# A change to a kernel

A Trainium2 kernel in Tile. Each change is traced through the code before it is run; then its result is given, and at the end why.

## The inputs

From the reference program:

~~~python
D_MODEL = 2048
BATCH = 1
SEQ = 256
DEPTH = 1
DA_HEADS = 4
DA_HD = 64
DA_W = DA_HEADS * 2 * DA_HD
SW_HEADS = 8
SW_KV = 2
SW_HD = 64
WINDOW = 128
SW_QW = SW_HEADS * SW_HD
SW_KW = SW_KV * SW_HD
MB_HEADS = 8
MB_HD = 64
MB_W = MB_HEADS * MB_HD
MB_BLOCK = 256
MB_TOPK = 3
MB_CHUNK = 32
Q_BLOCK = 128
N_BUCKETS = 32
MAX_DIST = 128
N_ATT_HEADS = DA_HEADS + SW_HEADS + MB_HEADS
N_BRANCH = 3
IN_W = 3 * DA_W + SW_QW + 2 * SW_KW + 3 * MB_W + N_BRANCH * D_MODEL
D_FF = 5632
CONV_W = 3
EPS = 1e-6
DEPTH_2 = 2
N_MIXERS = 2
GRID_W = 64
N_META = 16
NORM_EPS = 1e-6
ATTN_HEADS = 16
ATTN_KV_HEADS = 8
ATTN_GROUP = ATTN_HEADS // ATTN_KV_HEADS
ATTN_HEAD_DIM = 128
ATTN_WIDTH = ATTN_HEADS * ATTN_HEAD_DIM
ATTN_KV_WIDTH = ATTN_KV_HEADS * ATTN_HEAD_DIM
ATTN_IN = 2 * ATTN_WIDTH + 2 * ATTN_KV_WIDTH
ROPE_THETA = 10000.0
ROPE_AXIS_DIM = ATTN_HEAD_DIM // 2
GLA_HEADS = 4
GLA_KEY_DIM = D_MODEL // 2
GLA_VALUE_DIM = D_MODEL
GLA_HEAD_K = GLA_KEY_DIM // GLA_HEADS
def setup_inputs(seed=0):
    out = dict(first_inputs(seed))
    for name, value in second_inputs(seed + 1).items():
        if name != "x":
            out[name + "_2"] = value
    return out
def setup_inputs(seed=0):
    import zlib
    import numpy as np
    out = dict(_drawn_inputs(seed))
    spreads = {}
    factors = {'sinks': 4.641,
     'post_ffn_g': 3.465,
     'post_norm_2': 3.469,
     'attn_q_norm_2': 8.0,
     'attn_k_norm_2': 8.0,
     'gla_gk_bias_2': 2.671,
     'gla_o_norm_2': 6.124}
    for name, (base, spread) in spreads.items():
        noise = np.random.default_rng([zlib.crc32(name.encode()), seed]).standard_normal(out[name].shape)
        drawn = base * np.exp(spread * noise) if base else spread * noise
        out[name] = __import__('jax').numpy.asarray(drawn.astype(out[name].dtype))
    for name, factor in factors.items():
        out[name] = (out[name] * factor).astype(out[name].dtype)
    return out
~~~

## The kernel

This version passes the check below. Parts that the changes do not touch are left out, as marked.

~~~python
import math
from contextlib import ExitStack
import numpy as np
import concourse.bass as bass
import concourse.tile as tile
from concourse import mybir
F32 = mybir.dt.float32
F32R = mybir.dt.float32r
AF = mybir.ActivationFunctionType
ALU = mybir.AluOpType
AX = mybir.AxisListType
PSUM = bass.MemoryType.PSUM
DRAM = bass.MemoryType.DRAM
P = 128
D = 2048
S = 256
NM = 16
T2 = S + NM
DFF = 5632
EPS = 1e-6
NEG = -1e30
NT1 = [(0, 128), (128, 128)]
NT2 = [(0, 128), (128, 128), (256, 16)]
_COLS = [
# ... lines 25 to 29 left out
COL = {}
# ... lines 31 to 34 left out
NCOL = _n
class Net:
    def __init__(self, tc, ctx, d, out):
        self.tc, self.nc, self.d, self.out = tc, tc.nc, d, out
        self.const = ctx.enter_context(tc.tile_pool(name="const", bufs=1))
        self.wp = ctx.enter_context(tc.tile_pool(name="wp", bufs=1))
        self.gp = ctx.enter_context(tc.tile_pool(name="gp", bufs=1))
        self.sm = ctx.enter_context(tc.tile_pool(name="sm", bufs=1))
        self.dr = ctx.enter_context(tc.tile_pool(name="dr", bufs=1, space=DRAM))
        self.alt = 0
    def grp(self, T, name, dt=F32, n=4):
        return self.gp.tile([P, n, T], dt, tag="g", bufs=NG, name=name)
    def mm(self, name):
        return self.ps.tile([P, 512], F32, tag="mm", bufs=self.n_mm, name=name)
    def ms(self, name):
        return self.ps.tile([P, 512], F32, tag="ms", bufs=self.n_ms, name=name)
    def small(self, shape, name, bufs=2, dt=F32):
        return self.sm.tile(shape, dt, tag=name, bufs=bufs, name=name)
    def temp(self, shape, name, bufs=2, dt=F32):
        return self.tmp.tile(shape, dt, tag=name, bufs=bufs, name=name)
    def col(self, name, i=0):
        c = COL[name] + i
        return self.cols[:, c:c + 1]
    def colb(self, name, i, n, T):
        c = COL[name] + i
        return self.cols[:, c:c + n, None].to_broadcast([P, n, T])
    def copy(self, out, in_):
        self.alt ^= 1
        if self.alt:
            self.nc.scalar.activation(out, in_, AF.Copy)
        else:
            self.nc.vector.tensor_copy(out, in_)
    def wquad(self, w, g, q, ncols=512, kc=4):
        nc = self.nc
        raw = self.wp.tile([P, 4, 512], F32, tag="raw", bufs=RAWB, name="raw")
        nc.sync.dma_start(raw[:, :kc, :ncols], w[g, q].rearrange("p (k c) -> p k c", c=ncols))
        parts = []
        for j in range(0, kc, 2):
            wh = self.wp.tile([P, 2, 512], F32R, tag="wh", bufs=HLB, name="wh")
            wl = self.wp.tile([P, 2, 512], F32R, tag="wl", bufs=HLB, name="wl")
            r = raw[:, j:j + 2, :ncols]
            nc.scalar.activation(wh[:, :, :ncols], r, AF.Copy)
            nc.vector.tensor_sub(wl[:, :, :ncols], r, wh[:, :, :ncols].bitcast(F32))
            for i in range(2):
                parts.append((wh[:, i, :ncols], wl[:, i, :ncols]))
        return parts
    def gemm(self, w, g, KQ, ah, al, T, ncols=512, t0=0, name="mm", kc=4):
        nc = self.nc
        nch = (ncols + P - 1) // P
        per = 2 if T == S else 1
        tiles = [self.mm(f"{name}{i}") for i in range((nch + per - 1) // per)]
        for q in range(KQ):
            for j, (wh, wl) in enumerate(self.wquad(w, g, q, ncols, kc)):
                h, l = ah[q][:, j, t0:t0 + T], al[q][:, j, t0:t0 + T]
                first, last = (q == 0 and j == 0), (q == KQ - 1 and j == kc - 1)
                for c in range(nch):
                    m = min(P, ncols - c * P)
                    o = tiles[c // per][:m, (c % per) * T:(c % per) * T + T]
                    end = last and (c % per == per - 1 or c == nch - 1)
                    cs = slice(c * P, c * P + m)
                    nc.tensor.matmul(o, wh[:, cs], h, start=first and c % per == 0, stop=False, skip_group_check=True)
                    nc.tensor.matmul(o, wh[:, cs], l, start=False, stop=False, skip_group_check=True)
                    nc.tensor.matmul(o, wl[:, cs], h, start=False, stop=end, skip_group_check=True)
        out = []
        for i, t in enumerate(tiles):
            n = min(per, nch - i * per)
            out.append((t[:, :n * T].rearrange("p (c t) -> p c t", t=T), i * per, n))
        return out
    def gemm_tok(self, w, g, KQ, ah, al, name="mt"):
        nc = self.nc
        tiles = [self.mm(f"{name}{i}") for i in range(2)]
        for q in range(KQ):
            for j, (wh, wl) in enumerate(self.wquad(w, g, q)):
                first, last = (q == 0 and j == 0), (q == KQ - 1 and j == 3)
                for t in range(2):
                    h, l = ah[q][:, j, t * P:t * P + P], al[q][:, j, t * P:t * P + P]
                    nc.tensor.matmul(tiles[t], h, wh, start=first, stop=False)
                    nc.tensor.matmul(tiles[t], l, wh, start=False, stop=False)
                    nc.tensor.matmul(tiles[t], h, wl, start=False, stop=last)
        return tiles
    def rcols(self, sq, toks, inv_d, name="rc"):
        return self.rcols_n([sq], toks, inv_d, name)
    def rcols_n(self, sqs, toks, inv_d, name):
        nc = self.nc
        n = len(toks)
        pc = self.ms("pc")
        c = self.small([P, 16], name + "c")
        if toks[-1][1] < P:
            nc.vector.memset(c[:, :n * len(sqs)], 1.0)
        for i, sq in enumerate(sqs):
            for j, (t0, m) in enumerate(toks):
                nc.tensor.matmul(pc[:m, i * n + j:i * n + j + 1], sq[:, t0:t0 + m], self.ones[:, 0:1], start=True, stop=True)
        pv = pc[:, :n * len(sqs)].rearrange("p (i j) -> p i j", j=n)
        cv = c[:, :n * len(sqs)].rearrange("p (i j) -> p i j", j=n)
        full = n if toks[-1][1] == P else n - 1
        nc.vector.tensor_scalar(cv[:, :, :full], pv[:, :, :full], inv_d, EPS, op0=ALU.mult, op1=ALU.add)
        if full < n:
            m = toks[-1][1]
            nc.vector.tensor_scalar(cv[:m, :, full:], pv[:m, :, full:], inv_d, EPS, op0=ALU.mult, op1=ALU.add)
        r = self.small([P, 16], name)
        nc.gpsimd.tensor_tensor(r[:, :n * len(sqs)], c[:, :n * len(sqs)], self.mhalf[:, :n * len(sqs)], op=ALU.pow)
        return r
    def bcast(self, r, i0, toks, out):
        for j, (t0, m) in enumerate(toks):
            self.nc.tensor.matmul(out[:, t0:t0 + m], r[:m, i0 + j:i0 + j + 1].to_broadcast([m, P]), self.ident[:m, :m],
                                  start=True, stop=True)
    def rrow(self, sq, T, inv_d, name):
        toks = NT1 if T == S else NT2
        r = self.rcols(sq, toks, inv_d)
        pb = self.ms("pb")
        self.bcast(r, 0, toks, pb)
        R = self.small([P, T2], name, bufs=1)
        self.nc.vector.tensor_copy(R[:, :T], pb[:, :T])
        return R[:, :T], r
    def split(self, x, gname, gi, hi, lo, T, n=4):
        nc = self.nc
        for i in range(n):
            g = self.col(gname, gi + i)
            nc.scalar.activation(hi[:, i, :], x[:, i, :], AF.Copy, scale=g)
            nc.vector.scalar_tensor_tensor(lo[:, i, :], x[:, i, :], g, hi[:, i, :].bitcast(F32), op0=ALU.mult, op1=ALU.subtract)
    def sumsq(self, acc, x, T, first, n=4):
        nc = self.nc
        sq = self.grp(T, "sq")
        nc.scalar.activation(sq[:, :n, :T], x, AF.Square)
        for i in range(n):
            if first and i == 0:
                nc.vector.tensor_copy(acc, sq[:, 0, :T])
            else:
                nc.vector.tensor_add(acc, acc, sq[:, i, :T])
    def out_norm(self, w, KQ, yh, yl, T, gname, name):
        nc = self.nc
        acc = self.small([P, T2], "acc", bufs=2)[:, :T]
        zs = []
        for g in range(4):
            z = self.grp(T, f"{name}z{g}")
            zs.append(z)
            for b, (pv, c0, n) in enumerate(self.gemm(w, g, KQ, yh, yl, T, name=name)):
                sq = self.small([P, 2, T2], "sqz", bufs=1)
                nc.scalar.activation(sq[:, :n, :T], pv, AF.Square)
                for i in range(n):
                    nc.vector.tensor_scalar(z[:, c0 + i, :], pv[:, i, :], self.col(gname, g * 4 + c0 + i), None, op0=ALU.mult)
                for i in range(n):
                    if g == 0 and c0 + i == 0:
                        nc.vector.tensor_copy(acc, sq[:, 0, :T])
                    else:
                        nc.vector.tensor_add(acc, acc, sq[:, i, :T])
        R, _ = self.rrow(acc, T, 1.0 / D, "Rz")
        return zs, R
    def resid(self, zs, R, xs, T, gname, name):
        nc = self.nc
        hs, ls = [], []
        acc = self.small([P, T2], "acc", bufs=2)
        for g in range(4):
            z, x = zs[g], xs[g]
            hi, lo = self.grp(x.shape[2], f"{name}h{g}", F32R), self.grp(x.shape[2], f"{name}l{g}", F32R)
            step = 1 if g == 0 else 4
            for i in range(0, 4, step):
                zz = z[:, i:i + step, :T]
                nc.vector.tensor_mul(zz, zz, R[:, None, :].to_broadcast([P, step, T]))
                nc.vector.tensor_add(x[:, i:i + step, :T], x[:, i:i + step, :T], zz)
                for k in range(i, i + step):
                    gc = self.col(gname, g * 4 + k)
                    nc.scalar.activation(hi[:, k, :], x[:, k, :], AF.Copy, scale=gc)
                    nc.vector.scalar_tensor_tensor(lo[:, k, :], x[:, k, :], gc, hi[:, k, :].bitcast(F32), op0=ALU.mult, op1=ALU.subtract)
            self.sumsq(acc[:, :x.shape[2]], x, x.shape[2], g == 0)
            hs.append(hi)
            ls.append(lo)
        Rn, rc = self.rrow(acc[:, :xs[0].shape[2]], xs[0].shape[2], 1.0 / D, "Rn")
        return hs, ls, Rn, rc
    def evac(self, out, pv, R, n, T, scale=None):
        Rb = R[:, None, :T].to_broadcast([P, n, T])
        if scale is None:
            self.nc.vector.tensor_mul(out, pv, Rb)
        else:
            self.nc.vector.scalar_tensor_tensor(out, pv, scale, Rb, op0=ALU.mult, op1=ALU.mult)
    def consts(self):
        nc, d = self.nc, self.d
        self.cols = self.const.tile([P, NCOL], F32, name="cols")
        nc.gpsimd.dma_start(self.cols, d["cols"])
        self.ident = self.const.tile([P, P], F32, name="ident")
        nc.gpsimd.dma_start(self.ident, d["ident"])
        self.ones = self.const.tile([P, 1], F32, name="ones")
        nc.vector.memset(self.ones, 1.0)
        self.mhalf = self.const.tile([P, 16], F32, name="mhalf")
        nc.vector.memset(self.mhalf, -0.5)
    def bias_rows(self):
        nc, d = self.nc, self.d
        W = 384
        tab = self.gp.tile([32, 20], F32, tag="g", bufs=NG, name="tab")
        oh = self.gp.tile([32, W], F32, tag="g", bufs=NG, name="oh")
        mk = self.gp.tile([20, W], F32, tag="g", bufs=NG, name="mk")
# ... lines 226 to 228 left out
        pb = self.ms("pbias")
        nc.tensor.matmul(pb[:20, :W], tab, oh, start=True, stop=True)
        nc.vector.tensor_add(mk, mk, pb[:20, :W])
        rows = self.dr.tile([20, W], F32, name="rows")
        nc.gpsimd.dma_start(rows, mk)
        skew = self.dr.tile([20, P * (W + 1)], F32, name="skew")
# ... lines 235 to 237 left out
    def bias_tile(self, h0):
        W = 384
        t = self.grp(S, f"bias{h0}")
        sk = self.skew[h0:h0 + 4, :P * W].rearrange("h (p w) -> p h w", w=W)[:, :, P - 1:P - 1 + S]
        self.nc.gpsimd.dma_start(t, sk)
        return t
    def softmax4(self, maps, sinks=None):
        nc = self.nc
        E = self.temp([P, 4, 384], "E", bufs=2)
# ... lines 247 to 274 left out
    def scaled(self, E, ri, i):
        for t, sl in ((0, slice(0, 256)), (1, slice(256, 384))):
            c = 2 * i + t
            self.nc.vector.tensor_scalar(E[:, i, sl], E[:, i, sl], ri[:, c:c + 1], None, op0=ALU.mult)
    def pv(self, pr, v, out):
        nc = self.nc
        pt = self.ms("pt")
        nc.tensor.transpose(pt[:, 0:128], pr[:, 256:384], self.ident)
        nc.tensor.transpose(pt[:, 128:256], pr[:, 0:128], self.ident)
        nc.tensor.transpose(pt[:, 256:384], pr[:, 128:256], self.ident)
        pts = self.temp([P, 384], "pts", bufs=2)
        self.copy(pts, pt[:, :384])
        nc.tensor.matmul(out[:, 0:256], v[:, 0, :], pts[:, 0:256], start=True, stop=False)
        nc.tensor.matmul(out[:, 128:256], v[:, 1, :], pts[:, 256:384], start=False, stop=True)
    def to_parts(self, x, name, T=S):
        hi, lo = self.grp(T, name + "h", F32R), self.grp(T, name + "l", F32R)
        return hi, lo
    def put_parts(self, x, hi, lo):
        self.nc.scalar.activation(hi, x, AF.Copy)
        self.nc.vector.tensor_sub(lo, x, hi.bitcast(F32))
    def block1_mix(self):
        nc, d = self.nc, self.d
        w_in = d["w_in"]
        xs, ah, al = [], [], []
        acc = self.small([P, T2], "acc", bufs=2)
# ... lines 300 to 309 left out
        R, rc = self.rrow(acc[:, :S], S, 1.0 / D, "Rn")
# ... lines 311 to 327 left out
        nc.gpsimd.dma_start(snk, d["sinks"].partition_broadcast(P))
        def proj(gi, name, scale=None, ncols=512):
            t = self.grp(S, name)
            for pv, c0, n in self.gemm(w_in, gi, 4, ah, al, S, name=name) if ncols == 512 else \
                    self.gemm(d["w_in_b"], 0, 4, ah, al, S, ncols=ncols, name=name):
                self.evac(t[:, c0:c0 + n, :], pv, R, n, S, scale)
            return t
        def proj_tok(gi, name):
            v = self.gp.tile([P, 2, 512], F32, tag="g", bufs=NG, name=name)
            for t, pt in enumerate(self.gemm_tok(w_in, gi, 4, ah, al, name)):
                nc.vector.tensor_scalar(v[:, t, :], pt, rc[:, t:t + 1], None, op0=ALU.mult)
            return v
# ... lines 340 to 387 left out
        vb = self.gp.tile([P, 2, P], F32, tag="g", bufs=NG, name="vb")
# ... lines 389 to 394 left out
        qc, kc, vc = proj(4, "qc", 0.125), proj(5, "kc"), proj_tok(6, "vc")
# ... lines 396 to 402 left out
        for b, (w_o, yh, yl) in enumerate(((d["w_oa"], yah, yal), (d["w_ob"], ybh, ybl), (d["w_oc"], ych, ycl))):
            for g in range(4):
# ... lines 405 to 413 left out
                for pv, c0, n in self.gemm(w_o, g, 1, [yh], [yl], S, name="wo"):
                    thv, mv = th[:, c0:c0 + n, :], mix[g][:, c0:c0 + n, :]
                    dst = mv if b == 0 else thv
                    nc.vector.scalar_tensor_tensor(dst, thv, 1.0, pv, op0=ALU.add, op1=ALU.mult)
                    if b:
                        nc.vector.tensor_add(mv, mv, thv)
        mh, ml = [], []
        for g in range(4):
            hi, lo = self.grp(S, f"mh{g}", F32R), self.grp(S, f"ml{g}", F32R)
            nc.scalar.activation(hi, mix[g], AF.Copy, scale=0.5)
            nc.vector.scalar_tensor_tensor(lo, mix[g], 0.5, hi.bitcast(F32), op0=ALU.mult, op1=ALU.subtract)
            mh.append(hi)
            ml.append(lo)
        dump(self, "mix", mh, ml)
        zs, Rz = self.out_norm(d["w_out"], 4, mh, ml, S, "post_mix_g", "wout")
        xs = []
        for g in range(4):
            x = self.grp(S, f"xr{g}")
            nc.gpsimd.dma_start(x, d["x"][:, 4 * g:4 * g + 4, :])
            xs.append(x)
        return zs, Rz, xs
    def stash(self, xs, name):
        t = self.dr.tile([P, 16, xs[0].shape[2]], F32, name=name)
        for g in range(4):
            self.nc.gpsimd.dma_start(t[:, 4 * g:4 * g + 4, :], xs[g])
        return t
    def unstash(self, t, name, meta=None):
        xs = []
        T = t.shape[2]
        for g in range(4):
            x = self.grp(T if meta is None else T2, f"{name}{g}")
            self.nc.gpsimd.dma_start(x[:, :, :T], t[:, 4 * g:4 * g + 4, :])
            if meta is not None:
                self.nc.gpsimd.dma_start(x[:, :, T:], meta[:, 4 * g:4 * g + 4, :])
            xs.append(x)
        return xs
    def ffn(self, zs, Rz, xs):
        nc, d = self.nc, self.d
        ah, al, R, _ = self.resid(zs, Rz, xs, S, "pre_ffn_g", "f")
        dump(self, "x1", xs)
        x1 = self.stash(xs, "x1")
        fh, fl = [], []
        def conv(gi, c_base, name):
            u = self.temp([P, 4, S + 2], "u")
            nc.vector.memset(u[:, :, 0:2], 0.0)
            t = self.temp([P, 4, S], "cv", bufs=3)
            for pv, c0, n in self.gemm(d["w_up"], gi, 4, ah, al, S, name=name):
                self.evac(u[:, c0:c0 + n, 2:], pv, R, n, S)
                for c in range(c0, c0 + n):
                    k = c_base + c
                    nc.vector.tensor_scalar(t[:, c, :], u[:, c, 2:], self.col("conv_w2", k), self.col("conv_b", k),
                                            op0=ALU.mult, op1=ALU.add)
                    nc.vector.scalar_tensor_tensor(t[:, c, :], u[:, c, 1:S + 1], self.col("conv_w1", k), t[:, c, :],
                                                   op0=ALU.mult, op1=ALU.add)
                    nc.vector.scalar_tensor_tensor(t[:, c, :], u[:, c, 0:S], self.col("conv_w0", k), t[:, c, :],
                                                   op0=ALU.mult, op1=ALU.add)
            return t
        for i in range(11):
            gt = conv(2 * i, 4 * i, "gt")
            nc.scalar.activation(gt, gt, AF.Gelu_apprx_tanh)
            vl = conv(2 * i + 1, 44 + 4 * i, "vl")
            nc.vector.tensor_mul(gt, gt, vl)
            hi, lo = self.grp(S, f"fh{i}", F32R), self.grp(S, f"fl{i}", F32R)
            self.put_parts(gt, hi, lo)
            fh.append(hi)
            fl.append(lo)
        dump(self, "act", fh, fl)
        zs, Rz = self.out_norm(d["w_down"], 11, fh, fl, S, "post_ffn_g", "wdn")
        return zs, Rz, self.unstash(x1, "x1r", d["meta"])
    def attn2(self, zs, Rz, xs):
        nc, d = self.nc, self.d
        ah, al, R, _ = self.resid(zs, Rz, xs, S, "pre_norm0", "a")
        dump(self, "h0", xs)
        h0 = self.stash(xs, "h0")
        w = d["attn_w_in"]
        rope = self.grp(T2, "rope", n=2)
        nc.gpsimd.dma_start(rope, d["rope"])
        tabs = {}
        for n in ("q", "k"):
            t = self.temp([P, 2, T2], "rope" + n, bufs=1)
            nc.vector.tensor_scalar(t[:, 0], rope[:, 0], self.col(n + "_norm"), None, op0=ALU.mult)
            nc.vector.tensor_scalar(t[:, 1], rope[:, 1], self.col(n + "_norm_s"), None, op0=ALU.mult)
            tabs[n] = t
        def proj(gi, name):
            t = self.grp(T2, name)
            for pv, c0, n in self.gemm(w, gi, 4, ah, al, T2, name=name):
                self.evac(t[:, c0:c0 + n, :], pv, R, n, T2)
            return t
        def rotated(x, n, name):
            sq = self.grp(T2, name + "sq")
            nc.scalar.activation(sq, x, AF.Square)
            rot = self.grp(T2, name + "rot")
            for a, b in ((0, 32), (32, 0), (64, 96), (96, 64)):
                nc.gpsimd.dma_start(rot[a:a + 32], x[b:b + 32])
            t = tabs[n]
            nc.vector.tensor_mul(rot, rot, t[:, None, 1, :].to_broadcast([P, 4, T2]))
            nc.vector.tensor_mul(x, x, t[:, None, 0, :].to_broadcast([P, 4, T2]))
            nc.vector.tensor_add(x, x, rot)
            return sq
        ks, vs = [], []
# ... lines 514 to 523 left out
        vt = [self.gp.tile([P, 2, 512], F32, tag="g", bufs=NG, name=f"vt{t}") for t in range(3)]
        for i in range(2):
            v = proj(6 + i, f"v{i}")
            for t, (t0, m) in enumerate(NT2):
                pt = self.ms("pt")
                for c in range(4):
                    nc.tensor.transpose(pt[:m, c * P:(c + 1) * P], v[:, c, t0:t0 + m], self.ident)
                self.copy(vt[t][:m, i], pt[:m])
        os = []
        smeta = None
        for i in range(4):
            q = proj(i, f"q{i}")
            sq = rotated(q, "q", f"q{i}")
            rq = self.rcols_n([sq[:, c, :] for c in range(4)], NT1, 1.0 / P, "rq")
            qs = self.temp([P, 8], "qs")
            nc.vector.tensor_scalar(qs, rq[:, :8], P ** -0.5, None, op0=ALU.mult)
            if i % 2 == 0:
                smeta = self.ps.tile([P, 512], F32, tag="sm2", bufs=1, name="smeta")
            qm = self.temp([P, 2, 4 * NM], "qm")
            nc.vector.tensor_copy(qm[:, 0].rearrange("p (h t) -> p h t", h=4), q[:, :, S:T2])
            nc.vector.tensor_copy(qm[:, 1].rearrange("p (h t) -> p h t", h=4), sq[:, :, S:T2])
            for j in range(2):
                r0 = 64 * (i % 2) + 32 * j
                nc.tensor.matmul(smeta[r0:r0 + 32, 0:T2], qm[:, 0, 32 * j:32 * j + 32], ks[i // 2][:, 2 * (i % 2) + j, :],
                                 start=True, stop=True)
                nc.tensor.matmul(smeta[r0:r0 + 32, T2:T2 + 1], qm[:, 1, 32 * j:32 * j + 32], self.ones, start=True, stop=True)
            o = self.grp(T2, f"o{i}")
            os.append(o)
            for j in range(2):
                g = 2 * i + j
                k = ks[g // 4][:, g % 4, :]
                E = self.temp([P, 4, T2], "E")
# ... lines 556 to 590 left out
            E = self.temp([P, 4, T2], "E")
# ... lines 592 to 605 left out
            self.copy(pts[:16, 256:384], pt[:16, 256:384])
            po = self.ms("po")
            for a in range(4):
                g = 2 * (i - 1) + a
                cs = slice((g % 4) * P, (g % 4) * P + P)
                for b, (t0, m) in enumerate(NT2):
                    nc.tensor.matmul(po[:, 32 * a:32 * a + 32], vt[b][:m, g // 4, cs], pts[:m, b * P + 32 * a:b * P + 32 * a + 32],
                                     start=b == 0, stop=b == 2)
            for a in range(2):
                self.copy(os[i - 1 + a][:, :, S:T2], po[:, 64 * a:64 * a + 64].rearrange("p (h t) -> p h t", h=4))
        yh, yl = self.gated(os, w, 8, ah, al, R, T2)
        dump(self, "y0", yh, yl)
        zs, Rz = self.out_norm(d["attn_w_out"], 4, yh, yl, T2, "post_norm0", "wao")
        return zs, Rz, self.unstash(h0, "h0r")
    def gated(self, os, w, gi, ah, al, R, T):
        nc = self.nc
        yh, yl = [], []
        for i, o in enumerate(os):
            for pv, c0, n in self.gemm(w, gi + i, 4, ah, al, T, name="gate"):
                z = self.temp([P, n, T], "sz")
                s = self.temp([P, n, T], "ss", bufs=1)
                self.evac(z, pv, R, n, T)
                nc.scalar.activation(s, z, AF.Tanh, scale=0.5)
                nc.vector.scalar_tensor_tensor(s, s, 1.0, z, op0=ALU.add, op1=ALU.mult)
                ov = o[:, c0:c0 + n, :]
                nc.vector.scalar_tensor_tensor(ov, ov, 0.5, s, op0=ALU.mult, op1=ALU.mult)
            hi, lo = self.grp(T, f"yh{i}", F32R), self.grp(T, f"yl{i}", F32R)
            self.put_parts(o, hi, lo)
            yh.append(hi)
            yl.append(lo)
        return yh, yl
    def gla(self, zs, Rz, xs):
        nc, d = self.nc, self.d
        ah, al, R, _ = self.resid(zs, Rz, xs, T2, "pre_norm1", "g")
        dump(self, "h1", xs)
        h1 = self.stash([x[:, :, :S] for x in xs], "h1")
        w = d["gla_w_in"]
        tri = self.gp.tile([P, 6, P], F32, tag="g", bufs=NG, name="tri")
        nc.gpsimd.dma_start(tri, d["tri"])
        tri16 = self.temp([16, 16], "tri16", bufs=1)
        nc.gpsimd.dma_start(tri16, d["tri16"])
        le = self.temp([P, P], "le", bufs=1, dt=mybir.dt.int32)
        nc.gpsimd.dma_start(le, d["le"])
        up = self.gp.tile([33, 2, 512], F32, tag="g", bufs=NG, name="up0")
        up1 = self.gp.tile([33, 2, 512], F32, tag="g", bufs=NG, name="up1")
        ups = (up, up1)
        for i in range(2):
            nc.gpsimd.dma_start(ups[i], d["gk_up"][i].rearrange("r (a c) -> r a c", a=2))
        lr = self.temp([33, T2], "lr", bufs=1)
        nc.vector.memset(lr[32:33, :], 1.0)
        (pv, _, _), = self.gemm(d["gla_w_lr"], 0, 4, ah, al, T2, ncols=32, name="lr")
        nc.vector.tensor_mul(lr[0:32, :], pv[:32, 0, :], R[:32, :T2])
        def log_gate(i, t0, m, name):
            g = self.gp.tile([P, 2, 512], F32, tag="g", bufs=NG, name=name)
            e = self.gp.tile([P, 2, 512], F32, tag="g", bufs=NG, name=name + "e")
            for a in range(2):
                pz = self.ms("pz")
                nc.tensor.matmul(pz[:m], lr[:, t0:t0 + m], ups[i][:, a, :], start=True, stop=True)
                nc.scalar.activation(e[:m, a], pz[:m], AF.Abs)
                nc.vector.tensor_scalar(g[:m, a], pz[:m], 0.0, None, op0=ALU.min)
            nc.scalar.activation(e[:m], e[:m], AF.Exp, scale=-1.0)
            nc.scalar.activation(e[:m], e[:m], AF.Ln, bias=1.0)
            nc.vector.tensor_sub(g[:m], g[:m], e[:m])
            return g.rearrange("p a c -> p (a c)")
        gf = [log_gate(0, 0, P, "gf0"), log_gate(0, P, P, "gf1")]
        gm = log_gate(0, S, NM, "gm")
        gb = [log_gate(1, 0, P, "gb0"), log_gate(1, P, P, "gb1")]
        ks = []
        for i in range(2):
            t = self.grp(T2, f"k{i}")
            for pv, c0, n in self.gemm(w, 2 + i, 4, ah, al, T2, name="k"):
                self.evac(t[:, c0:c0 + n, :], pv, R, n, T2)
            ks.append(t)
        qs = []
        for i in range(2):
            t = self.grp(S, f"q{i}")
            for pv, c0, n in self.gemm(w, i, 4, ah, al, S, name="q"):
                self.evac(t[:, c0:c0 + n, :], pv, R, n, S, 1.0 / 16.0)
            qs.append(t)
        at = []
        for h in range(4):
# ... lines 687 to 711 left out
                def two(x, y, n):
                    v = x.rearrange("p (a t) -> p a t", a=n)
                    nc.vector.tensor_mul(v, v, y[:, None, :].to_broadcast([P, n, P]))
# ... lines 715 to 728 left out
            def two_chunks(out, kk, qq):
                for i, e in enumerate(dec):
                    nc.tensor.matmul(out, kk(e), qq(e), start=i == 0, stop=i == 1)
# ... lines 732 to 738 left out
            a0 = self.gp.tile([P, 3, S], F32, tag="g", bufs=NG, name=f"a{h}")
# ... lines 740 to 749 left out
        for h in range(4):
# ... lines 751 to 754 left out
            vts = self.gp.tile([P, 2, 512], F32, tag="g", bufs=NG, name=f"vt{h}")
# ... lines 756 to 762 left out
            a0, am = at[h]
            o = self.grp(S, f"o{h}")
            acc = self.small([P, T2], "acc", bufs=2)[:, :S]
            for b in range(2):
                po = self.ms("po")
                for c in range(2):
                    cs = slice((2 * b + c) * P, (2 * b + c + 1) * P)
                    ov = po[:, c * S:(c + 1) * S]
                    nc.tensor.matmul(ov, vt[0][:, cs], a0[:, 0, :], start=True, stop=False)
                    nc.tensor.matmul(ov, vt[1][:, cs], a0[:, 1, :], start=False, stop=False)
                    nc.tensor.matmul(ov, vt[2][:16, cs], am, start=False, stop=True)
                pov = po.rearrange("p (c t) -> p c t", c=2)
                sq = self.small([P, 2, T2], "sqz", bufs=1)
                nc.scalar.activation(sq[:, :, :S], pov, AF.Square)
                nc.vector.tensor_copy(o[:, 2 * b:2 * b + 2, :], pov)
                if b == 0:
                    nc.vector.tensor_add(acc, sq[:, 0, :S], sq[:, 1, :S])
                else:
                    nc.vector.tensor_add(acc, acc, sq[:, 0, :S])
                    nc.vector.tensor_add(acc, acc, sq[:, 1, :S])
            r = self.rcols(acc, NT1, 1.0 / 512)
            pb = self.ms("pb")
            self.bcast(r, 0, NT1, pb)
            for c in range(4):
                nc.vector.scalar_tensor_tensor(o[:, c, :], o[:, c, :], self.col("o_norm", c), pb[:, :S], op0=ALU.mult, op1=ALU.mult)
            os.append(o)
        yh, yl = self.gated(os, w, 8, ah, al, R, S)
        dump(self, "y1", yh, yl)
        zs, Rz = self.out_norm(d["gla_w_out"], 4, yh, yl, S, "post_norm1", "wgo")
        xs = self.unstash(h1, "h1r")
        for g in range(4):
            zz = zs[g]
            nc.vector.tensor_mul(zz, zz, Rz[:, None, :].to_broadcast([P, 4, S]))
            nc.vector.tensor_add(zz, zz, xs[g])
            nc.sync.dma_start(self.out[:, 4 * g:4 * g + 4, :], zz)
NG = 28
RAWB = 3
HLB = 3
DUMP = None
def dump(net, name, hi, lo=None):
    if DUMP is None or name not in DUMP:
        return
    hi = hi if isinstance(hi, list) else [hi]
    lo = lo if isinstance(lo, list) or lo is None else [lo]
    T = hi[0].shape[2]
    o = net.nc.dram_tensor("dump_" + name, [P, 4 * len(hi), T], F32, kind="ExternalOutput").ap()
    for g, h in enumerate(hi):
        t = net.sm.tile([P, 4, T], F32, tag="dump", bufs=1, name="dump")
        if lo is None:
            net.nc.vector.tensor_copy(t, h)
        else:
            net.nc.vector.tensor_add(t, h.bitcast(F32), lo[g].bitcast(F32))
        net.nc.sync.dma_start(o[:, 4 * g:4 * g + 4, :], t)
def body(ctx, tc, d, out):
    net = Net(tc, ctx, d, out)
    net.consts()
    with tc.tile_pool(name="ps", bufs=1, space=PSUM) as ps:
        net.ps, net.n_mm, net.n_ms = ps, 4, 4
        with tc.tile_pool(name="t1", bufs=1) as net.tmp:
            r = net.block1_mix()
        if STOP == 1:
            return
        with tc.tile_pool(name="t2", bufs=1) as net.tmp:
            r = net.ffn(*r)
    if STOP == 2:
        return
    with tc.tile_pool(name="ps2", bufs=1, space=PSUM) as ps:
        net.ps, net.n_mm, net.n_ms = ps, 4, 3
        with tc.tile_pool(name="t3", bufs=1) as net.tmp:
            r = net.attn2(*r)
        if STOP == 3:
            return
    with tc.tile_pool(name="ps3", bufs=1, space=PSUM) as ps:
        net.ps, net.n_mm, net.n_ms = ps, 4, 4
        with tc.tile_pool(name="t4", bufs=1) as net.tmp:
            net.gla(*r)
STOP = 0
def _groups(w, cols=512, kc=4):
    K, N = w.shape
    w = w.reshape(K // (P * kc), kc, P, N // cols, cols)
    return np.ascontiguousarray(w.transpose(3, 0, 2, 1, 4)).reshape(N // cols, K // (P * kc), P, kc * cols)
def _by_chunk(v):
    return np.asarray(v).reshape(-1, P).T
# ... lines 846 to 858 left out
    m["w_out"] = _groups(a["w_out"][0])
    wu = _groups(a["w_up"][0])
    m["w_up"] = np.ascontiguousarray(wu.reshape(2, 11, *wu.shape[1:]).swapaxes(0, 1)).reshape(wu.shape)
    m["w_down"] = _groups(a["w_down"][0])
# ... lines 863 to 879 left out
    m["attn_w_in"] = _groups(a["attn_w_in_2"][0])
    m["attn_w_out"] = _groups(a["attn_w_out_2"][0])
    wg = a["gla_w_in_2"][0]
    m["gla_w_in"] = _groups(wg[:, :6144])
    m["gla_w_lr"] = _groups(wg[:, 6144:], 32)
    m["gla_w_out"] = _groups(a["gla_w_out_2"][0])
# ... lines 886 to 918 left out
def build(m):
    import concourse.bacc as bacc
    nc = bacc.Bacc("TRN2", target_bir_lowering=False, num_devices=1)
    d = {}
    for name, v in m.items():
        d[name] = nc.dram_tensor(f"in_{name}_dram", v.shape, mybir.dt.from_np(v.dtype), kind="ExternalInput").ap()
    out = nc.dram_tensor("out_0_dram", (P, 16, S), F32, kind="ExternalOutput").ap()
    with tile.TileContext(nc) as tc, ExitStack() as ctx:
        body(ctx, tc, d, out)
    return nc
def kernel(**inputs):
    from concourse.bass_utils import run_bass_kernel_spmd as _run
    m = _layout(inputs)
    nc = build(m)
    r = _run(nc, [{f"in_{k}_dram": v for k, v in m.items()}], core_ids=[0])
    y = r.results[0]["out_0_dram"]
    return np.ascontiguousarray(y.transpose(1, 0, 2).reshape(D, S).T)[None]
~~~

## The check

Each version is built for the chip and then run in the instruction-level simulator with its race detector on. The run must end, and the outputs must be finite and agree with the reference within bounds. A version can fail by a data race, a semaphore race, a deadlock, NaN or inf, wrong values, a read of memory that it has not written, or a refusal by the build. The simulator fills memory that was never written with NaN and refuses most reads of bytes that still belong to an earlier tile. Tile gives a tile its slot at its first write; tiles of one tag take their slots in the order in which the code first writes them, while other ready work may be reordered; a deadlock over slots is found when the kernel is built.

## Change 1, to the kernel above

~~~diff
--- before.py
+++ after.py
@@ -42,12 +42,13 @@
         self.sm = ctx.enter_context(tc.tile_pool(name="sm", bufs=1))
         self.dr = ctx.enter_context(tc.tile_pool(name="dr", bufs=1, space=DRAM))
         self.alt = 0
+        self.pre = {}
     def grp(self, T, name, dt=F32, n=4):
         return self.gp.tile([P, n, T], dt, tag="g", bufs=NG, name=name)
     def mm(self, name):
-        return self.ps.tile([P, 512], F32, tag="mm", bufs=self.n_mm, name=name)
+        return self.ps.tile([P, 512], F32, tag="mm", bufs=MMB, name=name)
     def ms(self, name):
-        return self.ps.tile([P, 512], F32, tag="ms", bufs=self.n_ms, name=name)
+        return self.ps.tile([P, 512], F32, tag="ms", bufs=8 - MMB, name=name)
     def small(self, shape, name, bufs=2, dt=F32):
         return self.sm.tile(shape, dt, tag=name, bufs=bufs, name=name)
     def temp(self, shape, name, bufs=2, dt=F32):
@@ -65,6 +66,11 @@
         else:
             self.nc.vector.tensor_copy(out, in_)
     def wquad(self, w, g, q, ncols=512, kc=4):
+        if (w.name, g, q) in self.pre:
+            return self.pre.pop((w.name, g, q))
+        with self.tc.high_priority(offset=PRI):
+            return self.wquad_(w, g, q, ncols, kc)
+    def wquad_(self, w, g, q, ncols, kc):
         nc = self.nc
         raw = self.wp.tile([P, 4, 512], F32, tag="raw", bufs=RAWB, name="raw")
         nc.sync.dma_start(raw[:, :kc, :ncols], w[g, q].rearrange("p (k c) -> p k c", c=ncols))
@@ -78,6 +84,9 @@
             for i in range(2):
                 parts.append((wh[:, i, :ncols], wl[:, i, :ncols]))
         return parts
+    def ahead(self, w, g, n):
+        for q in range(n):
+            self.pre[w.name, g, q] = self.wquad_(w, g, q, 512, 4)
     def gemm(self, w, g, KQ, ah, al, T, ncols=512, t0=0, name="mm", kc=4):
         nc = self.nc
         nch = (ncols + P - 1) // P
@@ -114,25 +123,31 @@
         return tiles
     def rcols(self, sq, toks, inv_d, name="rc"):
         return self.rcols_n([sq], toks, inv_d, name)
+    def colsum(self, pc, sq, toks, first, last, i=0):
+        n = len(toks)
+        for j, (t0, m) in enumerate(toks):
+            self.nc.tensor.matmul(pc[:m, i * n + j:i * n + j + 1], sq[:, t0:t0 + m], self.ones[:, 0:1],
+                                  start=first and i == 0 and j == 0, stop=last, skip_group_check=True)
     def rcols_n(self, sqs, toks, inv_d, name):
+        pc = self.ms("pc")
+        for i, sq in enumerate(sqs):
+            self.colsum(pc, sq, toks, True, True, i)
+        return self.rpow(pc, len(sqs), toks, inv_d, name)
+    def rpow(self, pc, k, toks, inv_d, name):
         nc = self.nc
         n = len(toks)
-        pc = self.ms("pc")
         c = self.small([P, 16], name + "c")
-        if toks[-1][1] < P:
-            nc.vector.memset(c[:, :n * len(sqs)], 1.0)
-        for i, sq in enumerate(sqs):
-            for j, (t0, m) in enumerate(toks):
-                nc.tensor.matmul(pc[:m, i * n + j:i * n + j + 1], sq[:, t0:t0 + m], self.ones[:, 0:1], start=True, stop=True)
-        pv = pc[:, :n * len(sqs)].rearrange("p (i j) -> p i j", j=n)
-        cv = c[:, :n * len(sqs)].rearrange("p (i j) -> p i j", j=n)
         full = n if toks[-1][1] == P else n - 1
+        if full < n:
+            nc.vector.memset(c[:, :n * k], 1.0)
+        pv = pc[:, :n * k].rearrange("p (i j) -> p i j", j=n)
+        cv = c[:, :n * k].rearrange("p (i j) -> p i j", j=n)
         nc.vector.tensor_scalar(cv[:, :, :full], pv[:, :, :full], inv_d, EPS, op0=ALU.mult, op1=ALU.add)
         if full < n:
             m = toks[-1][1]
             nc.vector.tensor_scalar(cv[:m, :, full:], pv[:m, :, full:], inv_d, EPS, op0=ALU.mult, op1=ALU.add)
         r = self.small([P, 16], name)
-        nc.gpsimd.tensor_tensor(r[:, :n * len(sqs)], c[:, :n * len(sqs)], self.mhalf[:, :n * len(sqs)], op=ALU.pow)
+        nc.gpsimd.tensor_tensor(r[:, :n * k], c[:, :n * k], self.mhalf[:, :n * k], op=ALU.pow)
         return r
     def bcast(self, r, i0, toks, out):
         for j, (t0, m) in enumerate(toks):
@@ -157,49 +172,64 @@
         sq = self.grp(T, "sq")
         nc.scalar.activation(sq[:, :n, :T], x, AF.Square)
         for i in range(n):
-            if first and i == 0:
-                nc.vector.tensor_copy(acc, sq[:, 0, :T])
-            else:
-                nc.vector.tensor_add(acc, acc, sq[:, i, :T])
-    def out_norm(self, w, KQ, yh, yl, T, gname, name):
-        nc = self.nc
+            if first and i == 1:
+                nc.gpsimd.tensor_add(acc, sq[:, 0, :T], sq[:, 1, :T])
+            elif not first or i:
+                nc.gpsimd.tensor_add(acc, acc, sq[:, i, :T])
+    def out_norm(self, w, KQ, yh, yl, T, gname, name, nxt):
+        nc = self.nc
+        toks = NT1 if T == S else NT2
         acc = self.small([P, T2], "acc", bufs=2)[:, :T]
         zs = []
         for g in range(4):
             z = self.grp(T, f"{name}z{g}")
             zs.append(z)
-            for b, (pv, c0, n) in enumerate(self.gemm(w, g, KQ, yh, yl, T, name=name)):
-                sq = self.small([P, 2, T2], "sqz", bufs=1)
-                nc.scalar.activation(sq[:, :n, :T], pv, AF.Square)
+            if g == 3:
+                stat = self.ms("stat")
+                self.colsum(stat, acc, toks, True, False)
+            tiles = self.gemm(w, g, KQ, yh, yl, T, name=name)
+            for b, (pv, c0, n) in enumerate(tiles):
+                sq = self.small([P, 2, T2], "sqz", bufs=2)
                 for i in range(n):
-                    nc.vector.tensor_scalar(z[:, c0 + i, :], pv[:, i, :], self.col(gname, g * 4 + c0 + i), None, op0=ALU.mult)
-                for i in range(n):
-                    if g == 0 and c0 + i == 0:
+                    nc.scalar.activation(sq[:, i, :T], pv[:, i, :], AF.Square)
+                    if g == 3:
+                        self.colsum(stat, sq[:, i, :T], toks, False, c0 + i == 3)
+                    elif g == 0 and c0 + i == 0:
                         nc.vector.tensor_copy(acc, sq[:, 0, :T])
                     else:
                         nc.vector.tensor_add(acc, acc, sq[:, i, :T])
-        R, _ = self.rrow(acc, T, 1.0 / D, "Rz")
-        return zs, R
-    def resid(self, zs, R, xs, T, gname, name):
+                for i in range(n):
+                    nc.vector.tensor_scalar(z[:, c0 + i, :], pv[:, i, :], self.col(gname, g * 4 + c0 + i), None, op0=ALU.mult)
+        if nxt is not None:
+            self.ahead(*nxt)
+        r = self.rpow(stat, 1, toks, 1.0 / D, "rc")
+        pb = self.ms("pb")
+        self.bcast(r, 0, toks, pb)
+        return zs, pb
+    def resid(self, zs, pb, xs, T, gname, name):
         nc = self.nc
         hs, ls = [], []
-        acc = self.small([P, T2], "acc", bufs=2)
+        T1 = xs[0].shape[2]
+        acc = self.small([P, T2], "acc", bufs=2)[:, :T1]
+        R = self.small([P, T2], "Rz", bufs=1)[:, :T]
+        nc.scalar.activation(R, pb[:, :T], AF.Copy)
         for g in range(4):
             z, x = zs[g], xs[g]
-            hi, lo = self.grp(x.shape[2], f"{name}h{g}", F32R), self.grp(x.shape[2], f"{name}l{g}", F32R)
+            hi, lo = self.grp(T1, f"{name}h{g}", F32R), self.grp(T1, f"{name}l{g}", F32R)
             step = 1 if g == 0 else 4
             for i in range(0, 4, step):
                 zz = z[:, i:i + step, :T]
-                nc.vector.tensor_mul(zz, zz, R[:, None, :].to_broadcast([P, step, T]))
+                nc.vector.tensor_mul(zz, zz, (R if g else pb[:, :T])[:, None, :].to_broadcast([P, step, T]))
                 nc.vector.tensor_add(x[:, i:i + step, :T], x[:, i:i + step, :T], zz)
                 for k in range(i, i + step):
                     gc = self.col(gname, g * 4 + k)
                     nc.scalar.activation(hi[:, k, :], x[:, k, :], AF.Copy, scale=gc)
                     nc.vector.scalar_tensor_tensor(lo[:, k, :], x[:, k, :], gc, hi[:, k, :].bitcast(F32), op0=ALU.mult, op1=ALU.subtract)
-            self.sumsq(acc[:, :x.shape[2]], x, x.shape[2], g == 0)
             hs.append(hi)
             ls.append(lo)
-        Rn, rc = self.rrow(acc[:, :xs[0].shape[2]], xs[0].shape[2], 1.0 / D, "Rn")
+        for g in range(4):
+            self.sumsq(acc, xs[g], T1, g == 0)
+        Rn, rc = self.rrow(acc, T1, 1.0 / D, "Rn")
         return hs, ls, Rn, rc
     def evac(self, out, pv, R, n, T, scale=None):
         Rb = R[:, None, :T].to_broadcast([P, n, T])
@@ -425,13 +455,9 @@
             mh.append(hi)
             ml.append(lo)
         dump(self, "mix", mh, ml)
-        zs, Rz = self.out_norm(d["w_out"], 4, mh, ml, S, "post_mix_g", "wout")
-        xs = []
-        for g in range(4):
-            x = self.grp(S, f"xr{g}")
-            nc.gpsimd.dma_start(x, d["x"][:, 4 * g:4 * g + 4, :])
-            xs.append(x)
-        return zs, Rz, xs
+        xs = self.unstash(d["x"], "xr")
+        zs, pb = self.out_norm(d["w_out"], 4, mh, ml, S, "post_mix_g", "wout", (d["w_up"], 0, 2))
+        return zs, pb, xs
     def stash(self, xs, name):
         t = self.dr.tile([P, 16, xs[0].shape[2]], F32, name=name)
         for g in range(4):
@@ -447,9 +473,9 @@
                 self.nc.gpsimd.dma_start(x[:, :, T:], meta[:, 4 * g:4 * g + 4, :])
             xs.append(x)
         return xs
-    def ffn(self, zs, Rz, xs):
+    def ffn(self, zs, pb, xs):
         nc, d = self.nc, self.d
-        ah, al, R, _ = self.resid(zs, Rz, xs, S, "pre_ffn_g", "f")
+        ah, al, R, _ = self.resid(zs, pb, xs, S, "pre_ffn_g", "f")
         dump(self, "x1", xs)
         x1 = self.stash(xs, "x1")
         fh, fl = [], []
@@ -478,11 +504,12 @@
             fh.append(hi)
             fl.append(lo)
         dump(self, "act", fh, fl)
-        zs, Rz = self.out_norm(d["w_down"], 11, fh, fl, S, "post_ffn_g", "wdn")
-        return zs, Rz, self.unstash(x1, "x1r", d["meta"])
-    def attn2(self, zs, Rz, xs):
+        xs = self.unstash(x1, "x1r", d["meta"])
+        zs, pb = self.out_norm(d["w_down"], 11, fh, fl, S, "post_ffn_g", "wdn", (d["attn_w_in"], 4, 2))
+        return zs, pb, xs
+    def attn2(self, zs, pb, xs):
         nc, d = self.nc, self.d
-        ah, al, R, _ = self.resid(zs, Rz, xs, S, "pre_norm0", "a")
+        ah, al, R, _ = self.resid(zs, pb, xs, S, "pre_norm0", "a")
         dump(self, "h0", xs)
         h0 = self.stash(xs, "h0")
         w = d["attn_w_in"]
@@ -538,7 +565,7 @@
             qs = self.temp([P, 8], "qs")
             nc.vector.tensor_scalar(qs, rq[:, :8], P ** -0.5, None, op0=ALU.mult)
             if i % 2 == 0:
-                smeta = self.ps.tile([P, 512], F32, tag="sm2", bufs=1, name="smeta")
+                smeta = self.ms("smeta")
             qm = self.temp([P, 2, 4 * NM], "qm")
             nc.vector.tensor_copy(qm[:, 0].rearrange("p (h t) -> p h t", h=4), q[:, :, S:T2])
             nc.vector.tensor_copy(qm[:, 1].rearrange("p (h t) -> p h t", h=4), sq[:, :, S:T2])
@@ -615,8 +642,9 @@
                 self.copy(os[i - 1 + a][:, :, S:T2], po[:, 64 * a:64 * a + 64].rearrange("p (h t) -> p h t", h=4))
         yh, yl = self.gated(os, w, 8, ah, al, R, T2)
         dump(self, "y0", yh, yl)
-        zs, Rz = self.out_norm(d["attn_w_out"], 4, yh, yl, T2, "post_norm0", "wao")
-        return zs, Rz, self.unstash(h0, "h0r")
+        xs = self.unstash(h0, "h0r")
+        zs, pb = self.out_norm(d["attn_w_out"], 4, yh, yl, T2, "post_norm0", "wao", (d["gla_w_in"], 2, 2))
+        return zs, pb, xs
     def gated(self, os, w, gi, ah, al, R, T):
         nc = self.nc
         yh, yl = [], []
@@ -634,9 +662,9 @@
             yh.append(hi)
             yl.append(lo)
         return yh, yl
-    def gla(self, zs, Rz, xs):
+    def gla(self, zs, pb, xs):
         nc, d = self.nc, self.d
-        ah, al, R, _ = self.resid(zs, Rz, xs, T2, "pre_norm1", "g")
+        ah, al, R, _ = self.resid(zs, pb, xs, T2, "pre_norm1", "g")
         dump(self, "h1", xs)
         h1 = self.stash([x[:, :, :S] for x in xs], "h1")
         w = d["gla_w_in"]
@@ -651,6 +679,12 @@
         ups = (up, up1)
         for i in range(2):
             nc.gpsimd.dma_start(ups[i], d["gk_up"][i].rearrange("r (a c) -> r a c", a=2))
+        def keys(i):
+            t = self.grp(T2, f"k{i}")
+            for pv, c0, n in self.gemm(w, 2 + i, 4, ah, al, T2, name="k"):
+                self.evac(t[:, c0:c0 + n, :], pv, R, n, T2)
+            return t
+        ks = [keys(0)]
         lr = self.temp([33, T2], "lr", bufs=1)
         nc.vector.memset(lr[32:33, :], 1.0)
         (pv, _, _), = self.gemm(d["gla_w_lr"], 0, 4, ah, al, T2, ncols=32, name="lr")
@@ -670,12 +704,7 @@
         gf = [log_gate(0, 0, P, "gf0"), log_gate(0, P, P, "gf1")]
         gm = log_gate(0, S, NM, "gm")
         gb = [log_gate(1, 0, P, "gb0"), log_gate(1, P, P, "gb1")]
-        ks = []
-        for i in range(2):
-            t = self.grp(T2, f"k{i}")
-            for pv, c0, n in self.gemm(w, 2 + i, 4, ah, al, T2, name="k"):
-                self.evac(t[:, c0:c0 + n, :], pv, R, n, T2)
-            ks.append(t)
+        ks.append(keys(1))
         qs = []
         for i in range(2):
             t = self.grp(S, f"q{i}")
@@ -772,7 +801,7 @@
                     nc.tensor.matmul(ov, vt[1][:, cs], a0[:, 1, :], start=False, stop=False)
                     nc.tensor.matmul(ov, vt[2][:16, cs], am, start=False, stop=True)
                 pov = po.rearrange("p (c t) -> p c t", c=2)
-                sq = self.small([P, 2, T2], "sqz", bufs=1)
+                sq = self.small([P, 2, T2], "sqz", bufs=2)
                 nc.scalar.activation(sq[:, :, :S], pov, AF.Square)
                 nc.vector.tensor_copy(o[:, 2 * b:2 * b + 2, :], pov)
                 if b == 0:
@@ -788,14 +817,17 @@
             os.append(o)
         yh, yl = self.gated(os, w, 8, ah, al, R, S)
         dump(self, "y1", yh, yl)
-        zs, Rz = self.out_norm(d["gla_w_out"], 4, yh, yl, S, "post_norm1", "wgo")
         xs = self.unstash(h1, "h1r")
+        zs, pb = self.out_norm(d["gla_w_out"], 4, yh, yl, S, "post_norm1", "wgo", None)
         for g in range(4):
             zz = zs[g]
-            nc.vector.tensor_mul(zz, zz, Rz[:, None, :].to_broadcast([P, 4, S]))
+            nc.vector.tensor_mul(zz, zz, pb[:, None, :S].to_broadcast([P, 4, S]))
             nc.vector.tensor_add(zz, zz, xs[g])
             nc.sync.dma_start(self.out[:, 4 * g:4 * g + 4, :], zz)
 NG = 28
+MMB = 4
+PRI = 400
+TLS = True
 RAWB = 3
 HLB = 3
 DUMP = None
@@ -816,24 +848,19 @@
 def body(ctx, tc, d, out):
     net = Net(tc, ctx, d, out)
     net.consts()
-    with tc.tile_pool(name="ps", bufs=1, space=PSUM) as ps:
-        net.ps, net.n_mm, net.n_ms = ps, 4, 4
+    with tc.tile_pool(name="ps", bufs=1, space=PSUM) as net.ps:
         with tc.tile_pool(name="t1", bufs=1) as net.tmp:
             r = net.block1_mix()
         if STOP == 1:
             return
         with tc.tile_pool(name="t2", bufs=1) as net.tmp:
             r = net.ffn(*r)
-    if STOP == 2:
-        return
-    with tc.tile_pool(name="ps2", bufs=1, space=PSUM) as ps:
-        net.ps, net.n_mm, net.n_ms = ps, 4, 3
+        if STOP == 2:
+            return
         with tc.tile_pool(name="t3", bufs=1) as net.tmp:
             r = net.attn2(*r)
         if STOP == 3:
             return
-    with tc.tile_pool(name="ps3", bufs=1, space=PSUM) as ps:
-        net.ps, net.n_mm, net.n_ms = ps, 4, 4
         with tc.tile_pool(name="t4", bufs=1) as net.tmp:
             net.gla(*r)
 STOP = 0
@@ -923,7 +950,7 @@
     for name, v in m.items():
         d[name] = nc.dram_tensor(f"in_{name}_dram", v.shape, mybir.dt.from_np(v.dtype), kind="ExternalInput").ap()
     out = nc.dram_tensor("out_0_dram", (P, 16, S), F32, kind="ExternalOutput").ap()
-    with tile.TileContext(nc) as tc, ExitStack() as ctx:
+    with tile.TileContext(nc, schedule_with_timeline_sim=TLS) as tc, ExitStack() as ctx:
         body(ctx, tc, d, out)
     return nc
 def kernel(**inputs):
~~~

### Trace

1. Hunks in order.
- `self.pre` is new. `mm` takes `bufs=MMB` (4) and `ms` takes `8 - MMB` (4).
- `wquad` looks in `pre`, else calls `wquad_` at raised priority. `ahead` fills `pre` and uses the tags raw, wh and wl.
- `colsum`/`rpow` split `rcols_n`; starts fall on the first column only.
- `sumsq` adds move to GpSimd.
- `out_norm` gains the PSUM tile `stat`, `sqz` with two buffers, a prefetch, and returns `pb` in PSUM.
- `resid` reads `pb` and its SBUF copy `R`; its sums come after the loop.
- `unstash` now precedes `out_norm` in four places, on tag g.
- `smeta` moves to tag ms. `keys(0)` moves before the `lr` gemm. One PSUM pool spans all phases. The TileContext takes `schedule_with_timeline_sim`.

2. PSUM space. mm 4 plus ms 4 is 8 banks, the whole of a partition's 16 KiB. The old pools `ps` and `ps3` already held 4+4, so they had no room for a third tag. `ps2` held 4+3 plus `sm2`, and `sm2` is now ms. The sum stays at 8.

3. Prefetch slots. `ahead(d["w_up"], 0, 2)` makes two raw tiles of RAWB=3, but four wh and four wl tiles of HLB=3. Can the fourth wh ever be written? wh1 is released by the three matmul kinds of the next gemm's q=0, j=0. That gemm must therefore use only prefetched wh tiles until then, with no other wh tile ahead of it in the tag.
- In `ffn` the first gemm is `conv(0, ...)`, on w_up group 0. It pops q=0, reads wh1, and frees it; both of its first quads come from `pre`.
- In `gla` the first gemm is now `keys(0)`, group `2 + 0`, matching `(d["gla_w_in"], 2, 2)`. Had the `lr` gemm stayed first, its wh tiles would have stood behind wh4 with wh1 to wh3 held; the move of `keys(0)` removes that.
- In `attn2` the first gemm lies in left-out lines. Group 4 is what lies between `proj(i)` for i=0..3 and `proj(6 + i)`, so it is the key projection by elimination; its exact place is not shown.

The work before these gemms, `resid` and the norm, uses no wh. The blocked ACT write of wh4 holds only its own tag, and other ready work passes it.

4. Keys of `pre`. `w` is the same AP object from `d` at store and lookup, and `(name, g, q)` is unique per tensor. Popping removes each entry once. Each entry is used with 512 columns and kc=4, in `conv`, `proj` and `keys` alike. Whether an AP exposes `.name` is not shown; left as builder behaviour.

5. Tag g in `ffn`, the tightest place. `fh`, `fl` are 22 tiles. `xs = self.unstash(x1, ...)` now takes 4 before any z, making 26; z0 and z1 make 28 = NG. Where does z2 get its slot? Nothing in `xs` is released before `resid`, so a part tile must go, and each is last read by gemm g=3. Can gemm g=3 run while z2 is unwritten?
- T=S gives two mm tiles per gemm. g=0 takes banks A, B; g=1 takes C, D; g=2 takes A, B once z0 is written; g=3 needs C, D, freed by z1's writes and squares. z1 has a slot, so g=3's banks come free.
- Before gemm g=3 comes `self.colsum(stat, acc, ...)`, which needs g=2's squares in `acc`. The Square and the `acc` add precede the z write in the loop and need only `sqz`, whose readers are those adds. b=1's Square likewise needs no z2.
- Then gemm g=3, q=0 reads `fh[0]`, `fl[0]` for the last time, freeing two slots: z2, then z3 after more quads.

With 4 mm tiles the cycle is avoided; the blocked z2 write on Vector may also let the g=2, b=1 add pass, being other ready work.

6. Earlier in `ffn`: at i=9's end, ah/al 8 plus 20 parts is 28. `fh10` waits for ah/al, whose last reader is the i=10 vl gemm, needing no g tile. The x1r tiles come after that. No cycle. Elsewhere: `attn2` end has y parts 8, xs 4, z 4; block 1's end has mh/ml 8, xs 4, z 4 with `mix` going; `gla` start has ah/al 8, tri and ups 3, k 2, gates with temporaries, below 28.

7. `smeta` on ms. It stays live over two values of i while other ms tiles cycle through. Would a fixed rotation trap it? Slots come from a free pool, and ah/al already outlive more than 28 g tiles in `attn2`, which a rotation could not serve. Three ms slots remain for the rest, the number `n_ms` gave before; the second `smeta` follows the first one's readers.

8. `stat` accumulation. `colsum(stat, acc, toks, True, False)`: j=0 starts, j=1 (and j=2 for NT2) do not. The Trainium skill's PSUM page says a starting matmul clears the bits of the whole bank over the quadrants written, and a later one without start overwrites where the bit is clear. j=0 has m=128, so all four quadrants are cleared; column 1 overwrites, and column 2 with m=16 too. Then g=3's chunks 0, 1, 2, 3 add to set bits. Twelve chunks in `acc` plus four give all 16. `rcols_n` likewise starts once at i=0, j=0; distinct columns overwrite, the PE writing in issue order.

9. `rpow` reads. For NT2, `full`=2, and column 2 is read on 16 partitions only; `c` is set to 1.0 beforehand, so the GpSimd power reads no unwritten byte. `bcast` takes `r[:m]`.

10. `sumsq`: first, i=0 does nothing, i=1 writes sq0+sq1, i=2,3 add; for g>0 all four add. Operands are SBUF, legal for GpSimd. The calls in block 1 are in left-out lines.

11. `resid`: `pb` (PSUM) times `zz` (SBUF) is a single PSUM tensor input, as the Trainium skill's PSUM page requires for VectorE. For g>0 the copy `R` is used, written by ScalarE first. In `attn2` T=S while x is T2 wide: `pb[:, :S]` was written by NT1's two broadcasts, and x's tail was loaded from meta. `acc` is read over T1, as written. In `gla`'s end `pb[:, None, :S]` is fully written.

12. `pb` outlives `out_norm` and crosses temp pools; it belongs to `net.ps`, which stays open until the end. ms has four slots with `pb` held, and `rrow` needs two more. `keys` uses R before `lr`, after `resid` returned it.

13. SBUF grows by one `sqz` buffer, 2·272·4 = 2176 bytes; the total cannot be formed from what is printed.

14. Weighing: no failure is found. The riskiest new access is z2 of `out_norm` in `ffn`, first written with all 28 slots full; four mm banks let gemm g=3 free `fh[0]`. The unseen first gemm of `attn2`, the SBUF total and the attribute `.name` leave some doubt. The forecast is a pass.

Verdict before the run: it passes the check (chance of passing: 80 in 100).

### Result

The version passed the check.

## Why change 1 passed

A near version deadlocked:

~~~text
DeadlockException: Deadlock detected!
Tile raw_20476 (needed by I-20477, InstDMACopy from kernel.py::76) is waiting for a slot of tag 'raw' (without tag= or offset=, a tile's tag is its name) of pool 'wp' (bufs=3); all of that tag's slots are held by raw_20294, raw_20432, raw_20454.
Tile wh_20300 (needed by I-20302, InstActivation from kernel.py::82) is waiting for a slot of tag 'wh' (without tag= or offset=, a tile's tag is its name) of pool 'wp' (bufs=3); all of that tag's slots are held by wh_20286, wh_20290, wh_20296.
If the tiles on a line above must be live at the same time, raise bufs= for their tag or give some of them another tag.
  line 958, in kernel: nc = build(m)
[cut]
~~~

From that version to this one:

~~~diff
--- before.py
+++ after.py
@@ -680,4 +680,10 @@
         for i in range(2):
             nc.gpsimd.dma_start(ups[i], d["gk_up"][i].rearrange("r (a c) -> r a c", a=2))
+        def keys(i):
+            t = self.grp(T2, f"k{i}")
+            for pv, c0, n in self.gemm(w, 2 + i, 4, ah, al, T2, name="k"):
+                self.evac(t[:, c0:c0 + n, :], pv, R, n, T2)
+            return t
+        ks = [keys(0)]
         lr = self.temp([33, T2], "lr", bufs=1)
         nc.vector.memset(lr[32:33, :], 1.0)
@@ -699,10 +705,5 @@
         gm = log_gate(0, S, NM, "gm")
         gb = [log_gate(1, 0, P, "gb0"), log_gate(1, P, P, "gb1")]
-        ks = []
-        for i in range(2):
-            t = self.grp(T2, f"k{i}")
-            for pv, c0, n in self.gemm(w, 2 + i, 4, ah, al, T2, name="k"):
-                self.evac(t[:, c0:c0 + n, :], pv, R, n, T2)
-            ks.append(t)
+        ks.append(keys(1))
         qs = []
         for i in range(2):
~~~

The place most likely to break is the prefetch. `self.ahead(*nxt)` with `(d["gla_w_in"], 2, 2)` writes two raw tiles and four wh and four wl tiles, while `HLB = 3`. The fourth wh can be written only after the first is read for the last time. The next gemm must therefore read prefetched parts before any other wh tile is needed. `ks = [keys(0)]` does this: its gemm asks for group `2 + 0` of `gla_w_in`, so `wquad` returns `self.pre.pop(...)` and its matmuls free the first wh.

In the near version the first gemm was `lr`, on `gla_w_lr`, which is not in `pre`. Its parts stand behind `wh_20300` in the tag. The message shows `wh_20300` waiting while three wh tiles hold every slot. Likely these are the four prefetched tiles, and `raw_20432`, `raw_20454` and the waiting `raw_20476` are the first three quads of `lr`. The keys gemm that would free a wh tile came after `lr`, and its mm tiles stand behind the unwritten mm tile of `lr` in their tag, so nothing moved.

The deciding rule comes from the code's slot counts and from the stated Tile rule that tiles of one tag are first written in code order. The message confirms it.

The trace in hindsight. Step 3 decided it, and it named the fault of the near version exactly.

Two details of step 3 are false. "wh1 is released by the three matmul kinds of the next gemm's q=0, j=0": one wh tile is `[P, 2, 512]`, so it serves j=0 and j=1, and only two of the three matmul kinds read it (the third reads wl): four matmul calls per column chunk. "holds only its own tag": the blocked write also keeps the second raw tile, likely `raw_20294` in the message. Neither alters the outcome.

Steps 3, 6 and 7 rested in part on left-out lines of `attn2`; step 10 left block 1's calls open. The pass settles, for the checker, the first gemm of `attn2`, the SBUF total and `w.name`. It settles nothing about the chip.

To carry over. When weights are prefetched into more tiles than their tag has slots, check that the next user of that tag in code order reads the prefetched tiles before it needs any other tile of the tag, since a different gemm in between waits behind the unwritten one.
